# Issue slot of the second vector-table load in the prologue schedule of the fused two-block kernel

A Trainium2 kernel in Tile, reviewed for correctness before it was run.

## The reference

~~~python
import math
import jax, jax.numpy as jnp
from jax import lax
import numpy as np
D_MODEL = 2048
BATCH = 1
SEQ = 256
DEPTH = 1
HEAD_DIM = 128
D_MIX = D_MODEL
GLA_HEADS = D_MIX // 2 // HEAD_DIM
GLA_DK = HEAD_DIM // 2
GLA_DV = HEAD_DIM
GLA_RANK = 16
GLA_TAU = 16.0
GLA_CHUNK = 64
FOX_HEADS = D_MIX // 4 // HEAD_DIM
FOX_BLOCK = 128
MEM_HEADS = 4
MEM_TOKENS = 256
N_OUT_HEADS = GLA_HEADS + FOX_HEADS + MEM_HEADS
D_FF = 4 * D_MODEL
EPS = 1e-6
def _in_widths():
    return (
        GLA_HEADS * GLA_DK,
        GLA_HEADS * GLA_DK,
        GLA_HEADS * GLA_DV,
        GLA_HEADS * GLA_DV,
        GLA_RANK,
        FOX_HEADS * HEAD_DIM,
        FOX_HEADS * HEAD_DIM,
        FOX_HEADS * HEAD_DIM,
        FOX_HEADS * HEAD_DIM,
        FOX_HEADS,
        MEM_HEADS * HEAD_DIM,
        MEM_HEADS * HEAD_DIM,
    )
def _split_points():
    pts, acc = [], 0
    for w in _in_widths()[:-1]:
        acc += w
        pts.append(acc)
    return pts
def rms_norm(x, g):
    xf = x.astype(jnp.float32)
    y = xf * lax.rsqrt(jnp.mean(xf * xf, axis=-1, keepdims=True) + EPS)
    return (y * g.astype(jnp.float32)).astype(x.dtype)
def _heads(t, h):
    return t.reshape(t.shape[0], t.shape[1], h, -1).transpose(0, 2, 1, 3)
def gla_chunked(q, k, v, log_a):
    B, H, S, DK = q.shape
    DV = v.shape[-1]
    C = GLA_CHUNK
    n = S // C
    def to_chunks(t):
        return t.reshape(B, H, n, C, t.shape[-1]).transpose(2, 0, 1, 3, 4)
    qc = to_chunks(q * (DK ** -0.5))
    kc, vc, gc = to_chunks(k), to_chunks(v), to_chunks(log_a)
    causal = jnp.tril(jnp.ones((C, C), dtype=bool))[:, :, None]
    def step(state, xs):
        qi, ki, vi, gi = xs
        b = jnp.cumsum(gi.astype(jnp.float32), axis=2)
        inter = jnp.einsum('bhck,bhkv->bhcv', qi * jnp.exp(b), state)
        rel = b[:, :, :, None, :] - b[:, :, None, :, :]
        decay = jnp.exp(jnp.where(causal, rel, -jnp.inf))
        scores = jnp.einsum('bhik,bhijk,bhjk->bhij', qi.astype(jnp.float32), decay,
                            ki.astype(jnp.float32))
        intra = jnp.einsum('bhij,bhjv->bhiv', scores, vi.astype(jnp.float32))
        b_last = b[:, :, -1:, :]
        new_state = (jnp.exp(b_last[:, :, 0, :])[..., None] * state
                     + jnp.einsum('bhck,bhcv->bhkv', ki * jnp.exp(b_last - b),
                                  vi.astype(jnp.float32)))
        return new_state, inter + intra
    state0 = jnp.zeros((B, H, DK, DV), jnp.float32)
    _, out = lax.scan(step, state0, (qc, kc, vc, gc))
    return out.transpose(1, 2, 0, 3, 4).reshape(B, H, S, DV)
def forgetting_attention(q, k, v, log_f):
    B, H, S, D = q.shape
    scale = D ** -0.5
    c = jnp.cumsum(log_f.astype(jnp.float32), axis=-1)
    outs = []
    for i in range(S // FOX_BLOCK):
        q0, q1 = i * FOX_BLOCK, (i + 1) * FOX_BLOCK
        qb, kb, vb = q[:, :, q0:q1], k[:, :, :q1], v[:, :, :q1]
        logits = (jnp.einsum('bhqd,bhkd->bhqk', qb, kb).astype(jnp.float32) * scale
                  + c[:, :, q0:q1, None] - c[:, :, None, :q1])
        mask = (q0 + jnp.arange(FOX_BLOCK))[:, None] >= jnp.arange(q1)[None, :]
        p = jax.nn.softmax(jnp.where(mask, logits, -jnp.inf), axis=-1)
        outs.append(jnp.einsum('bhqk,bhkd->bhqd', p.astype(v.dtype), vb))
    return jnp.concatenate(outs, axis=2)
def first_inputs(seed: int = 0) -> dict:
    key = jax.random.key(seed)
    ks = jax.random.split(key, 20)
    n = jax.random.normal
    d_in = sum(_in_widths())
    return {
        "x": n(ks[0], (BATCH, SEQ, D_MODEL), jnp.float32),
        "mem": n(ks[1], (BATCH, MEM_TOKENS, D_MODEL), jnp.float32),
        "attn_norm_g": 1.0 + 0.02 * n(ks[2], (D_MODEL,), jnp.float32),
        "w_in": n(ks[3], (D_MODEL, d_in), jnp.float32) * D_MODEL ** -0.5,
        "gla_a_w2": n(ks[4], (GLA_RANK, GLA_HEADS * GLA_DK), jnp.float32) * GLA_RANK ** -0.5,
        "gla_a_b": 0.5 * n(ks[5], (GLA_HEADS * GLA_DK,), jnp.float32),
        "fox_f_b": 3.0 + 0.5 * n(ks[6], (FOX_HEADS,), jnp.float32),
        "fox_q_norm_g": 1.0 + 0.02 * n(ks[7], (HEAD_DIM,), jnp.float32),
        "fox_k_norm_g": 1.0 + 0.02 * n(ks[8], (HEAD_DIM,), jnp.float32),
        "mem_norm_g": 1.0 + 0.02 * n(ks[9], (D_MODEL,), jnp.float32),
        "w_mem_kv": n(ks[10], (D_MODEL, 2 * MEM_HEADS * HEAD_DIM), jnp.float32) * D_MODEL ** -0.5,
        "mem_q_norm_g": 1.0 + 0.02 * n(ks[11], (HEAD_DIM,), jnp.float32),
        "mem_k_norm_g": 1.0 + 0.02 * n(ks[12], (HEAD_DIM,), jnp.float32),
        "out_norm_g": 1.0 + 0.02 * n(ks[13], (N_OUT_HEADS * HEAD_DIM,), jnp.float32),
        "w_out": n(ks[14], (N_OUT_HEADS * HEAD_DIM, D_MODEL), jnp.float32) * (N_OUT_HEADS * HEAD_DIM) ** -0.5,
        "mlp_norm_g": 1.0 + 0.02 * n(ks[15], (D_MODEL,), jnp.float32),
        "w_up": n(ks[16], (D_MODEL, D_FF), jnp.float32) * D_MODEL ** -0.5,
        "w_down": n(ks[17], (D_FF, D_MODEL), jnp.float32) * D_FF ** -0.5,
    }
def first_block(x, mem, attn_norm_g, w_in, gla_a_w2, gla_a_b, fox_f_b, fox_q_norm_g,
              fox_k_norm_g, mem_norm_g, w_mem_kv, mem_q_norm_g, mem_k_norm_g,
              out_norm_g, w_out, mlp_norm_g, w_up, w_down):
    B, S, _ = x.shape
    h = x
    for _layer in range(DEPTH):
        xn = rms_norm(h, attn_norm_g)
        proj = xn @ w_in
        (gq, gk, gv, gg, ga, fq, fk, fv, fg, ff, mq, mg) = jnp.split(proj, _split_points(), axis=-1)
        log_a = jax.nn.log_sigmoid((ga @ gla_a_w2 + gla_a_b).astype(jnp.float32)) / GLA_TAU
        gla_o = gla_chunked(_heads(gq, GLA_HEADS), _heads(gk, GLA_HEADS),
                            _heads(gv, GLA_HEADS), _heads(log_a, GLA_HEADS))
        gla_o = gla_o.astype(x.dtype).transpose(0, 2, 1, 3)
        fq_h = rms_norm(_heads(fq, FOX_HEADS), fox_q_norm_g)
        fk_h = rms_norm(_heads(fk, FOX_HEADS), fox_k_norm_g)
        log_f = jax.nn.log_sigmoid((ff + fox_f_b).astype(jnp.float32)).transpose(0, 2, 1)
        fox_o = forgetting_attention(fq_h, fk_h, _heads(fv, FOX_HEADS), log_f)
        fox_o = fox_o.astype(x.dtype).transpose(0, 2, 1, 3)
        mn = rms_norm(mem, mem_norm_g)
        mk, mv = jnp.split(mn @ w_mem_kv, 2, axis=-1)
        mk = rms_norm(mk.reshape(B, mem.shape[1], MEM_HEADS, HEAD_DIM), mem_k_norm_g)
        mv = mv.reshape(B, mem.shape[1], MEM_HEADS, HEAD_DIM)
        mq_h = rms_norm(mq.reshape(B, S, MEM_HEADS, HEAD_DIM), mem_q_norm_g)
        m_logits = jnp.einsum('bshd,bmhd->bhsm', mq_h, mk).astype(jnp.float32) * HEAD_DIM ** -0.5
        m_p = jax.nn.softmax(m_logits, axis=-1)
        mem_o = jnp.einsum('bhsm,bmhd->bshd', m_p.astype(mv.dtype), mv)
        o = jnp.concatenate([gla_o, fox_o, mem_o], axis=2)
        o = rms_norm(o, out_norm_g.reshape(N_OUT_HEADS, HEAD_DIM)).reshape(B, S, -1)
        gate = jnp.concatenate([jax.nn.silu(gg), jax.nn.sigmoid(fg), jax.nn.sigmoid(mg)], axis=-1)
        h = h + (o * gate) @ w_out
        u = jax.nn.relu(rms_norm(h, mlp_norm_g) @ w_up)
        h = h + (u * u) @ w_down
    return h
N_MIXERS = 2
N_A_LAYERS = (DEPTH + N_MIXERS - 1) // N_MIXERS
N_B_LAYERS = DEPTH // N_MIXERS
HGRN_EXPAND = 128
HGRN_HEADS = D_MODEL // HGRN_EXPAND
HGRN_KEY_DIM = HGRN_HEADS * HGRN_EXPAND
HGRN_HEAD_V = D_MODEL // HGRN_HEADS
CHUNK = 64
CONV_WIDTH = 3
FFN_DIM = 5632
def rmsnorm(x, w):
    x32 = x.astype(jnp.float32)
    y = x32 * lax.rsqrt(jnp.mean(x32 * x32, axis=-1, keepdims=True) + EPS)
    return (y * w.astype(jnp.float32)).astype(x.dtype)
def dwconv3(z, w):
    L = z.shape[1]
    zp = jnp.pad(z, ((0, 0), (1, 1), (0, 0)))
    return w[0] * zp[:, :L] + w[1] * zp[:, 1:L + 1] + w[2] * zp[:, 2:]
def chunked_gated_recurrence(q, k, log_f, v):
    N, H, L, K = q.shape
    V = v.shape[-1]
    n_chunks = L // CHUNK
    def to_chunks(t):
        return t.reshape(N, H, n_chunks, CHUNK, t.shape[-1]).transpose(2, 0, 1, 3, 4)
    causal_in_chunk = jnp.tril(jnp.ones((CHUNK, CHUNK), dtype=bool))[:, :, None]
    def step(S, inp):
        qi, ki, gi, vi = inp
        b = jnp.cumsum(gi, axis=2)
        inter = jnp.einsum('nhtk,nhkv->nhtv', qi * jnp.exp(b), S)
        diff = b[:, :, :, None, :] - b[:, :, None, :, :]
        decay = jnp.exp(jnp.where(causal_in_chunk, diff, -jnp.inf))
        scores = jnp.einsum('nhtk,nhsk,nhtsk->nhts', qi, ki, decay)
        intra = jnp.einsum('nhts,nhsv->nhtv', scores, vi)
        b_last = b[:, :, -1]
        k_dec = ki * jnp.exp(b_last[:, :, None, :] - b)
        S_new = jnp.exp(b_last)[..., None] * S + jnp.einsum('nhck,nhcv->nhkv', k_dec, vi)
        return S_new, inter + intra
    S0 = jnp.zeros((N, H, K, V), jnp.float32)
    _, o = lax.scan(step, S0, (to_chunks(q), to_chunks(k), to_chunks(log_f), to_chunks(v)))
    return o.transpose(1, 2, 0, 3, 4).reshape(N, H, L, V)
def hgrn2_mixer(h, w_in, w_out, g_norm_w, lb_fwd, lb_bwd):
    B_, L, _ = h.shape
    K, D = HGRN_KEY_DIM, D_MODEL
    u = h @ w_in
    q, f_f, f_b, v, g = jnp.split(u, [K, 2 * K, 3 * K, 3 * K + D], axis=-1)
    q = jax.nn.silu(q)
    def gates(f_raw, lb):
        f = lb + (1.0 - lb) * jax.nn.sigmoid(f_raw.astype(jnp.float32))
        return 1.0 - f, jnp.log(f)
    k_f, lf_f = gates(f_f, lb_fwd)
    k_b, lf_b = gates(f_b, lb_bwd)
    def heads(t, d):
        return t.reshape(t.shape[0], L, HGRN_HEADS, d).transpose(0, 2, 1, 3).astype(jnp.float32)
    rev = lambda t: t[:, ::-1]
    qs = heads(jnp.concatenate([q, rev(q)], axis=0), HGRN_EXPAND)
    ks = heads(jnp.concatenate([k_f, rev(k_b)], axis=0), HGRN_EXPAND)
    ls = heads(jnp.concatenate([lf_f, rev(lf_b)], axis=0), HGRN_EXPAND)
    vs = heads(jnp.concatenate([v, rev(v)], axis=0), HGRN_HEAD_V)
    o = chunked_gated_recurrence(qs, ks, ls, vs)
    o = o[:B_] + o[B_:, :, ::-1]
    o = o.transpose(0, 2, 1, 3)
    gh = g.reshape(B_, L, HGRN_HEADS, HGRN_HEAD_V)
    o = rmsnorm(o, g_norm_w) * jax.nn.silu(gh.astype(jnp.float32))
    return o.reshape(B_, L, D).astype(h.dtype) @ w_out
def short_conv_mixer(h, w_in, w_conv, w_out):
    u = h @ w_in
    gate_b, gate_c, x_in = jnp.split(u, 3, axis=-1)
    z = dwconv3(gate_c * x_in, w_conv)
    return (gate_b * z) @ w_out
def conv_ffn(h, w_in, w_conv, w_out):
    up = dwconv3(h @ w_in, w_conv)
    gate, val = jnp.split(up, 2, axis=-1)
    return (jax.nn.silu(gate) * val) @ w_out
def second_inputs(seed: int = 0) -> dict:
    key = jax.random.key(seed)
    ks = jax.random.split(key, 16)
    D, K, F = D_MODEL, HGRN_KEY_DIM, FFN_DIM
    nrm = lambda k, shape, scale: jax.random.normal(k, shape, jnp.float32) * scale
    return {
        "x": nrm(ks[0], (BATCH, SEQ, D), 1.0),
        "hgrn_w_in": nrm(ks[1], (N_A_LAYERS, D, 3 * K + 2 * D), D ** -0.5),
        "hgrn_w_out": nrm(ks[2], (N_A_LAYERS, D, D), D ** -0.5),
        "hgrn_gnorm": 1.0 + nrm(ks[3], (N_A_LAYERS, HGRN_HEAD_V), 0.02),
        "hgrn_lower_bounds": nrm(ks[4], (2, N_A_LAYERS, K), 1.0),
        "sconv_w_in": nrm(ks[5], (N_B_LAYERS, D, 3 * D), D ** -0.5),
        "sconv_w_conv": nrm(ks[6], (N_B_LAYERS, CONV_WIDTH, D), CONV_WIDTH ** -0.5),
        "sconv_w_out": nrm(ks[7], (N_B_LAYERS, D, D), D ** -0.5),
        "ffn_w_in": nrm(ks[8], (DEPTH, D, 2 * F), D ** -0.5),
        "ffn_w_conv": nrm(ks[9], (DEPTH, CONV_WIDTH, 2 * F), CONV_WIDTH ** -0.5),
        "ffn_w_out": nrm(ks[10], (DEPTH, F, D), F ** -0.5),
        "norm_pre_mix": 1.0 + nrm(ks[11], (DEPTH, D), 0.02),
        "norm_post_mix": 1.0 + nrm(ks[12], (DEPTH, D), 0.02),
        "norm_pre_ffn": 1.0 + nrm(ks[13], (DEPTH, D), 0.02),
        "norm_post_ffn": 1.0 + nrm(ks[14], (DEPTH, D), 0.02),
    }
def second_block(x, hgrn_w_in, hgrn_w_out, hgrn_gnorm, hgrn_lower_bounds,
              sconv_w_in, sconv_w_conv, sconv_w_out,
              ffn_w_in, ffn_w_conv, ffn_w_out,
              norm_pre_mix, norm_post_mix, norm_pre_ffn, norm_post_ffn):
    lb = jnp.cumsum(jax.nn.softmax(hgrn_lower_bounds.astype(jnp.float32), axis=1), axis=1)
    lb = lb - lb[:, :1]
    for i in range(DEPTH):
        j = i // N_MIXERS
        h = rmsnorm(x, norm_pre_mix[i])
        if i % N_MIXERS == 0:
            m = hgrn2_mixer(h, hgrn_w_in[j], hgrn_w_out[j], hgrn_gnorm[j], lb[0, j], lb[1, j])
        else:
            m = short_conv_mixer(h, sconv_w_in[j], sconv_w_conv[j], sconv_w_out[j])
        x = x + rmsnorm(m, norm_post_mix[i])
        h = rmsnorm(x, norm_pre_ffn[i])
        x = x + rmsnorm(conv_ffn(h, ffn_w_in[i], ffn_w_conv[i], ffn_w_out[i]), norm_post_ffn[i])
    return x
def setup_inputs(seed=0):
    out = dict(first_inputs(seed))
    for name, value in second_inputs(seed + 1).items():
        if name != "x":
            out[name + "_2"] = value
    return out
def reference(
    x, mem, attn_norm_g, w_in, gla_a_w2, gla_a_b, fox_f_b, fox_q_norm_g, fox_k_norm_g,
    mem_norm_g, w_mem_kv, mem_q_norm_g, mem_k_norm_g, out_norm_g, w_out, mlp_norm_g, w_up,
    w_down, hgrn_w_in_2, hgrn_w_out_2, hgrn_gnorm_2, hgrn_lower_bounds_2, sconv_w_in_2,
    sconv_w_conv_2, sconv_w_out_2, ffn_w_in_2, ffn_w_conv_2, ffn_w_out_2, norm_pre_mix_2,
    norm_post_mix_2, norm_pre_ffn_2, norm_post_ffn_2,
):
    x = first_block(
        x, mem, attn_norm_g, w_in, gla_a_w2, gla_a_b, fox_f_b, fox_q_norm_g, fox_k_norm_g,
        mem_norm_g, w_mem_kv, mem_q_norm_g, mem_k_norm_g, out_norm_g, w_out, mlp_norm_g, w_up,
        w_down,
    )
    return second_block(
        x, hgrn_w_in_2, hgrn_w_out_2, hgrn_gnorm_2, hgrn_lower_bounds_2, sconv_w_in_2,
        sconv_w_conv_2, sconv_w_out_2, ffn_w_in_2, ffn_w_conv_2, ffn_w_out_2, norm_pre_mix_2,
        norm_post_mix_2, norm_pre_ffn_2, norm_post_ffn_2,
    )
_drawn_inputs = setup_inputs
def setup_inputs(seed=0):
    import zlib
    import numpy as np
    out = dict(_drawn_inputs(seed))
    spreads = {}
    factors = {'fox_q_norm_g': 8.0,
     'fox_k_norm_g': 8.0,
     'mem_norm_g': 6.067,
     'mem_q_norm_g': 8.0,
     'mem_k_norm_g': 8.0,
     'out_norm_g': 4.189,
     'hgrn_gnorm_2': 141.343,
     'norm_pre_mix_2': 15.488,
     'norm_post_mix_2': 29.932,
     'norm_pre_ffn_2': 4.294,
     'norm_post_ffn_2': 77.729,
     'mlp_norm_g': 3.337}
    for name, (base, spread) in spreads.items():
        noise = np.random.default_rng([zlib.crc32(name.encode()), seed]).standard_normal(out[name].shape)
        drawn = base * np.exp(spread * noise) if base else spread * noise
        out[name] = __import__('jax').numpy.asarray(drawn.astype(out[name].dtype))
    for name, factor in factors.items():
        out[name] = (out[name] * factor).astype(out[name].dtype)
    return out
~~~

## The kernel before

This version read memory that it had not written, or went out of bounds:

~~~text
RuntimeError: Attempt to read data for sbuf tensor vec_82 (id: 6) accessed memory that's uninitialized
~~~

Parts that the change does not touch are left out, as marked.

~~~python
from collections import deque
from contextlib import ExitStack
import concourse.bass as bass
import concourse.tile as tile
from concourse import mybir
from concourse._compat import with_exitstack
F32 = mybir.dt.float32
F32R = mybir.dt.float32r
U8 = mybir.dt.uint8
I32 = mybir.dt.int32
AF = mybir.ActivationFunctionType
ALU = mybir.AluOpType
AX = mybir.AxisListType
P = 128
S = 256
NT = 2
D = 2048
KD = D // P
DFF = 8192
FFN = 5632
EPS = 1e-6
BLK = 512
NEG = -1.0e30
V_ATTN, V_MEM, V_OUT, V_MLP, V_PMIX, V_PFFN = 0, 16, 32, 48, 64, 80
V_LB = 96
V_GLAB = 128
V_CONV = 132
V_FQ, V_FK, V_MQ, V_MK, V_GN, V_FB = 396, 397, 398, 399, 400, 401
V_N = 402
RAW_BUFS = 3
W_BUFS = 4
# ... lines 32 to 37 left out
class Stream:
# ... lines 39 to 53 left out
    def dma(self, upto):
        while self.n_dma < min(upto, len(self.tiles)):
            ap, n = self.tiles[self.n_dma]
            t = self.pool.tile([P, 2048], F32, tag="raw", name="raw", bufs=RAW_BUFS)
            if self.n_dma == 0:
                self.nc.sync.dma_start(out=t[:, :n // 2], in_=ap[:, :n // 2])
                self.nc.sync.dma_start(out=t[:, n // 2:n], in_=ap[:, n // 2:])
            else:
                self.nc.sync.dma_start(out=t[:, :n], in_=ap)
            self.raw[self.n_dma] = t
            self.n_dma += 1
    def ensure(self, upto):
        nc = self.nc
        while self.n_split < min(upto, len(self.units)):
# ... lines 68 to 70 left out
            h = self.pool.tile([P, 1024], F32R, tag="wh", name="wh", bufs=W_BUFS)
            l = self.pool.tile([P, 1024], F32R, tag="wl", name="wl", bufs=W_BUFS)
# ... lines 73 to 93 left out
def block_kernel(ctx: ExitStack, tc: tile.TileContext, a: dict, out: bass.AP):
    nc = tc.nc
    cst = ctx.enter_context(tc.tile_pool(name="cst", bufs=1))
    wp = ctx.enter_context(tc.tile_pool(name="wp", bufs=1))
    big = ctx.enter_context(tc.tile_pool(name="big", bufs=1))
    scr = ctx.enter_context(tc.tile_pool(name="scr", bufs=1))
    tk = ctx.enter_context(tc.tile_pool(name="tk", bufs=6))
    sm = ctx.enter_context(tc.tile_pool(name="sm", bufs=4))
    pg = ctx.enter_context(tc.tile_pool(name="pg", bufs=2, space=bass.MemoryType.PSUM))
    pt = ctx.enter_context(tc.tile_pool(name="pt", bufs=2, space=bass.MemoryType.PSUM))
    pa = ctx.enter_context(tc.tile_pool(name="pa", bufs=2, space=bass.MemoryType.PSUM))
# ... lines 105 to 153 left out
    def products(ps, t, act, k, w, o, first, last):
        need(lambda: (k, t) in act.ready, prio)
        xh = act.h[:, k, t * P:(t + 1) * P]
        xl = act.l[:, k, t * P:(t + 1) * P]
# ... lines 158 to 161 left out
    def gemm(act, kts, nblk, evac, apart=(), evac_t=None):
        ks = [4 * kt + i for kt in kts for i in range(4)]
        n = len(ks)
        for b in range(nblk):
            ps = [pg.tile([P, BLK], F32, tag=f"g{t}", name=f"g{t}") for t in range(NT)]
# ... lines 167 to 194 left out
    vec = cst.tile([P, V_N], F32, name="vec")
    ident = cst.tile([P, P], F32, name="ident")
    masks = cst.tile([P, 6, 64], U8, name="masks")
    cmasks = cst.tile([P, 6, 64], U8, name="cmasks")
    id64 = cst.tile([P, 64], F32, name="id64")
    cneg = cst.tile([P, P], F32, name="cneg")
    ones = cst.tile([P, 48], F32, name="ones")
    mhalf = cst.tile([P, 8], F32, name="mhalf")
    lb = cst.tile([P, 32], F32, name="lb")
    omlb = cst.tile([P, 32], F32, name="omlb")
    qg = cst.tile([P, 2], F32, name="qg")
    def tok(name):
        return tk.tile([P, BLK], F32, tag="tok", name=name)
    def consts():
        nc.gpsimd.memset(ident, 0.0)
        nc.gpsimd.affine_select(out=ident, in_=ident, pattern=[[-1, P]], compare_op=ALU.not_equal,
                                fill=1.0, base=0, channel_multiplier=1)
        nc.gpsimd.memset(cneg, 0.0)
        nc.gpsimd.affine_select(out=cneg, in_=cneg, pattern=[[-1, P]], compare_op=ALU.is_ge,
                                fill=NEG, base=0, channel_multiplier=1)
        nc.gpsimd.memset(ones, 1.0)
        nc.gpsimd.memset(mhalf, -0.5)
    def mask_consts():
        s1, s2 = tok("s1"), tok("s2")
        ip, ii, ix = (s1[:, i * 64:(i + 1) * 64].bitcast(I32) for i in range(3))
        xf, ge, xc = (s2[:, i * 64:(i + 1) * 64] for i in range(3))
        nc.gpsimd.iota(ip[0:64], pattern=[[0, 64]], base=0, channel_multiplier=1)
        nc.gpsimd.iota(ip[64:P], pattern=[[0, 64]], base=0, channel_multiplier=1)
        nc.gpsimd.iota(ii, pattern=[[1, 64]], base=0, channel_multiplier=0)
        yield
        nc.vector.tensor_tensor(out=id64, in0=ident[:, 0:64], in1=ident[:, 64:P], op=ALU.add)
        nc.vector.tensor_tensor(out=ix, in0=ip, in1=ii, op=ALU.bitwise_xor)
        nc.vector.tensor_tensor(out=ge, in0=ii, in1=ip, op=ALU.is_gt)
        nc.vector.tensor_copy(out=xf, in_=ix)
        nc.vector.tensor_tensor(out=xc, in0=xf, in1=ge, op=ALU.mult)
        yield
        for x, mk in ((xf, masks), (xc, cmasks)):
            for lv in range(6):
                nc.vector.tensor_scalar(out=ge, in0=x, scalar1=float(1 << lv), scalar2=None, op0=ALU.is_ge)
                nc.vector.scalar_tensor_tensor(out=mk[:, lv], in0=x, scalar=float(2 << lv), in1=ge,
                                               op0=ALU.is_lt, op1=ALU.mult)
                if lv % 2:
                    yield
    def vec_consts():
        lr = vec[:, V_LB:V_LB + 32]
        nc.vector.tensor_tensor(out=lb, in0=lr, in1=lr, op=ALU.subtract)
        nc.scalar.activation(out=lb, in_=lb, func=AF.Exp)
        nc.vector.reciprocal(out=omlb, in_=lb)
        nc.vector.tensor_tensor(out=lb, in0=lb, in1=omlb, op=ALU.mult)
        nc.vector.tensor_tensor(out=lb, in0=lb, in1=lb, op=ALU.subtract)
        nc.vector.tensor_scalar(out=omlb, in0=lb, scalar1=-1.0, scalar2=1.0, op0=ALU.mult, op1=ALU.add)
        for i, c in enumerate((V_FQ, V_MQ)):
            nc.vector.tensor_scalar(out=qg[:, i:i + 1], in0=vec[:, c:c + 1], scalar1=float(P) ** -0.5,
                                    scalar2=None, op0=ALU.mult)
    def rstd_of(ssq, n, width, tag):
        v = sm.tile([P, 8], F32, tag="v", name="v")
        r = sm.tile([P, 8], F32, tag=tag, name=tag)
        nc.vector.tensor_scalar(out=v[:, :n], in0=ssq, scalar1=1.0 / width, scalar2=EPS,
                                op0=ALU.mult, op1=ALU.add)
        nc.gpsimd.tensor_tensor(out=r[:, :n], in0=v[:, :n], in1=mhalf[:, :n], op=ALU.pow)
        return r
    def ssq_total(parts, nb):
        s = sm.tile([P, 8], F32, tag="ssq", name="ssq")
        nc.vector.tensor_reduce(out=s[:, :NT], in_=parts[:, :NT * nb].rearrange("p (t b) -> p t b", b=nb),
                                axis=AX.X, op=ALU.add)
        return s[:, :NT]
    def head_rms(xs, nh):
        n = nh * len(xs)
        s = sm.tile([P, 8], F32, tag="hs", name="hs")
        for i, x3 in enumerate(xs):
            sq3 = tok("sq")[:, :nh * P].rearrange("p (h e) -> p h e", e=P)
            nc.vector.tensor_tensor(out=sq3, in0=x3, in1=x3, op=ALU.mult)
            nc.vector.tensor_reduce(out=s[:, i * nh:(i + 1) * nh], in_=sq3, axis=AX.X, op=ALU.add)
        r = rstd_of(s[:, :n], n, P, "hr")
        yield
        yield
        for i, x3 in enumerate(xs):
            nc.vector.tensor_tensor(out=x3, in0=x3,
                                    in1=r[:, i * nh:(i + 1) * nh].unsqueeze(2).to_broadcast([P, nh, P]),
                                    op=ALU.mult)
    def transpose2(pool, srcs, f0):
        ps = pool.tile([P, 2, S], F32, tag="t", name="tp")
        for f in range(2):
            for t in range(NT):
                nc.tensor.transpose(ps[:, f, t * P:(t + 1) * P], srcs[t][:, (f0 + f) * P:(f0 + f + 1) * P], ident)
        return ps
    def split_out(ps, act, k0, gain=None, shared=False):
        if gain is None:
            nc.scalar.copy(out=act.h[:, k0:k0 + 2], in_=ps)
            nc.vector.tensor_tensor(out=act.l[:, k0:k0 + 2], in0=ps, in1=act.h[:, k0:k0 + 2].bitcast(F32),
                                    op=ALU.subtract)
        elif shared:
            g = vec[:, gain:gain + 1]
            nc.scalar.activation(out=act.h[:, k0:k0 + 2], in_=ps, func=AF.Copy, scale=g)
            nc.vector.scalar_tensor_tensor(out=act.l[:, k0:k0 + 2], in0=ps, scalar=g,
                                           in1=act.h[:, k0:k0 + 2].bitcast(F32), op0=ALU.mult, op1=ALU.subtract)
        else:
            for f in range(2):
                g = vec[:, gain + k0 + f:gain + k0 + f + 1]
                nc.scalar.activation(out=act.h[:, k0 + f], in_=ps[:, f], func=AF.Copy, scale=g)
            for f in range(2):
                g = vec[:, gain + k0 + f:gain + k0 + f + 1]
                nc.vector.scalar_tensor_tensor(out=act.l[:, k0 + f], in0=ps[:, f], scalar=g,
                                               in1=act.h[:, k0 + f].bitcast(F32), op0=ALU.mult, op1=ALU.subtract)
        act.ready.update((k0 + f, t) for f in range(2) for t in range(NT))
    def to_act(srcs, act, k0, gain=None, shared=False, wait=2):
        for _ in range(wait):
            yield
        for f0 in (0, 2):
            ps = transpose2(pt, srcs, f0)
            split_out(ps, act, k0 + f0, gain, shared)
            yield
    def block_t(src, b, t, act, gain):
        ps = pt.tile([P, 4, P], F32, tag="t", name="tp")
        for f in range(4):
            c = (4 * b + f) * P
            nc.tensor.transpose(ps[:, f], src[:, c:c + P], ident)
        hs = [act.h[:, 4 * b + f, t * P:(t + 1) * P] for f in range(4)]
        ls = [act.l[:, 4 * b + f, t * P:(t + 1) * P] for f in range(4)]
        gs = [vec[:, gain + 4 * b + f:gain + 4 * b + f + 1] for f in range(4)]
        for f in range(4):
            nc.scalar.activation(out=hs[f], in_=ps[:, f], func=AF.Copy, scale=gs[f])
        for f in range(4):
            nc.vector.scalar_tensor_tensor(out=ls[f], in0=ps[:, f], scalar=gs[f], in1=hs[f].bitcast(F32),
                                           op0=ALU.mult, op1=ALU.subtract)
            act.ready.add((4 * b + f, t))
    def new_act(region):
        return Act(big.tile([P, KD, S], F32R, tag=region + "h", name=region + "h"),
                   big.tile([P, KD, S], F32R, tag=region + "l", name=region + "l"))
    def load_chunk(src, c):
        r = scr.tile([P, 4, S], F32, tag=f"s{c}", name="ld")
        nc.sync.dma_start(out=r, in_=src[:, 4 * c:4 * c + 4])
        return r
    def split_in(act, chunk, k, gain):
        g = vec[:, gain + k:gain + k + 1]
        x = chunk[:, k % 4]
        nc.scalar.activation(out=act.h[:, k], in_=x, func=AF.Copy, scale=g)
        nc.vector.scalar_tensor_tensor(out=act.l[:, k], in0=x, scalar=g, in1=act.h[:, k].bitcast(F32),
                                       op0=ALU.mult, op1=ALU.subtract)
        act.ready.update((k, t) for t in range(NT))
    h = big.tile([P, NT, D], F32, tag="h", name="h")
    def scaled(ps, r, name):
        o = []
        for t in range(NT):
            x = tok(name)
            nc.scalar.activation(out=x, in_=ps[t], func=AF.Copy, scale=r[:, t:t + 1])
            o.append(x)
        return o
    def block_ssq(x, parts, i):
        j = tok("junk")
        nc.scalar.activation(out=j, in_=x, func=AF.Square, accum_out=parts[:, i:i + 1])
    def residual(b, ps, parts=None):
        c = slice(b * BLK, (b + 1) * BLK)
        for t in range(NT):
            nc.vector.tensor_tensor(out=h[:, t, c], in0=ps[t], in1=h[:, t, c], op=ALU.add)
            if parts is not None:
                block_ssq(h[:, t, c], parts, t * 4 + b)
        return [h[:, t, c] for t in range(NT)]
    def new_parts():
        return sm.tile([P, 8], F32, tag="parts", name="parts")
    with tc.manual_schedule():
        memT, xT = new_act("C"), new_act("B")
        nc.sync.dma_start(out=vec[:, 0:V_OUT], in_=a["vec"][:, 0:V_OUT])
        r = scr.tile([P, 4, S], F32, tag="s0", name="ld")
        nc.sync.dma_start(out=r[:, 0:2], in_=a["memT"][:, 0:2])
        st.dma(1)
        nc.sync.dma_start(out=r[:, 2:4], in_=a["memT"][:, 2:4])
        ch = [r, load_chunk(a["memT"], 1)]
        st.dma(2)
        ch.append(load_chunk(a["memT"], 2))
        st.dma(3)
        ch.append(load_chunk(a["memT"], 3))
        memtok = scr.tile([P, NT, D], F32, tag="o", name="memtok")
        consts()
        def split_mem():
            for k in range(KD):
                split_in(memT, ch[k // 4], k, V_MEM)
                yield
        prio.append(split_mem())
        adv(prio)
        adv(prio)
        w2 = tk.tile([48, BLK], F32, tag="w2", name="w2", bufs=1)
        rm, rx = [None], [None]
        def early():
            q = D // 2
            ss = [sm.tile([P, 8], F32, tag="parts", name="ssm") for _ in range(2)]
            rs = [rm, rx]
            chx = {}
            def load(dst, src, i):
                c = slice((i % 2) * q, (i % 2 + 1) * q)
                nc.sync.dma_start(out=dst[:, i // 2, c], in_=src[:, i // 2, c])
            def square(src, i, j):
                c = slice((i % 2) * q, (i % 2 + 1) * q)
                nc.scalar.activation(out=memtok[:, i // 2, c], in_=src[:, i // 2, c], func=AF.Square,
                                     accum_out=ss[j][:, i:i + 1])
                if i == 3:
                    rs[j][0] = rstd_of(ssq_total(ss[j], 2), NT, D, "rmx")
            def xload(c):
                chx[c] = load_chunk(a["xT"], c)
            plan = {}
            def at(step, f, *args):
                plan.setdefault(step, []).append((f, args))
            for i in range(4):
                at(3 + 3 * i, load, memtok, a["mem"], i)
                at(15 + i, square, memtok, i, 0)
                at(14 + 3 * i, xload, i)
                at(27 + 3 * i, load, h, a["x"], i)
                at(40 + i, square, h, i, 1)
                for f in range(4):
                    at(18 + 3 * i + f, split_in, xT, i, f)
            at(24, lambda: nc.sync.dma_start(out=vec[:, V_OUT:], in_=a["vec"][:, V_OUT:]))
            at(32, lambda: nc.sync.dma_start(out=w2[32:48], in_=a["gla_w2"]))
            masks_gen = mask_consts()
            for step in range(50):
                for f, args in plan.get(step, ()):
                    if f is split_in:
                        split_in(args[0], chx[args[1]], 4 * args[1] + args[2], V_ATTN)
                    else:
                        f(*args)
                if step >= 33:
                    next(masks_gen, None)
                yield
        bg.append(early())
        mkT = scr.tile([P, 4, S], F32, tag="s4", name="mkT")
        mv = scr.tile([P, NT, BLK], F32, tag="s5", name="mv", bufs=2)
        done = set()
        def qk_heads(toks, dst, gain, key):
            yield from head_rms([x.rearrange("p (h e) -> p h e", e=P) for x in toks], 4)
            yield
            yield
            for f0 in (0, 2):
                ps = transpose2(pt, toks, f0)
                nc.scalar.activation(out=dst[:, f0:f0 + 2], in_=ps, func=AF.Copy, scale=gain)
                yield
            done.add(key)
        def evac_mem(b, ps):
            if b == 0:
                def gen():
                    for _ in range(4):
                        yield
                    yield from qk_heads(scaled(ps, rm[0], "mk"), mkT, vec[:, V_MK:V_MK + 1], "mk")
                prio.append(gen())
            else:
                for t in range(NT):
                    nc.scalar.activation(out=mv[:, t], in_=ps[t], func=AF.Copy, scale=rm[0][:, t:t + 1])
        gemm(memT, range(4), 2, evac_mem)
        need(lambda: (KD - 1, 0) in xT.ready, bg)
        Ch = big.tile([P, 4, 1024], F32, tag="Ch", name="gla1")
        Cl = big.tile([P, 4, 1024], F32, tag="Cl", name="gla2")
        gT, gQ, gK = Ch[:, 0], Ch[:, 1], Ch[:, 2]
        gv = [Ch[:, 3].rearrange("p (t e) -> p t e", t=NT), Cl[:, 3].rearrange("p (t e) -> p t e", t=NT)]
        gAd = Cl[:, 0:2].rearrange("p a (h i) -> p a h i", i=P)
        gAo = Cl[:, 2].rearrange("p (h i) -> p h i", i=P)
        o = scr.tile([P, NT, D], F32, tag="o", name="o")
        fc = cst.tile([4, 2, S], F32, name="fc")
        def log_sigmoid(xs):
            for x, t1 in xs:
                nc.vector.scalar_tensor_tensor(out=t1, in0=x, scalar=-1.0, in1=x, op0=ALU.mult, op1=ALU.min)
            for x, t1 in xs:
                nc.scalar.activation(out=t1, in_=t1, func=AF.Exp)
            for x, t1 in xs:
                nc.scalar.activation(out=t1, in_=t1, func=AF.Ln, bias=ones[0:t1.shape[0], 0:1])
            for x, t1 in xs:
                nc.vector.scalar_tensor_tensor(out=x, in0=x, scalar=0.0, in1=t1, op0=ALU.min, op1=ALU.subtract)
        def small_block():
            wh, wl = st.next()
            sp = pa.tile([P, 2, S], F32, tag="t", name="sp")
            for k in range(KD):
                c = slice(k * 48, (k + 1) * 48)
                nc.tensor.matmul(sp[0:48, 0], lhsT=wh[:, c], rhs=xT.h[:, k], start=k == 0, stop=False)
                nc.tensor.matmul(sp[0:48, 0], lhsT=wh[:, c], rhs=xT.l[:, k], start=False, stop=False)
                nc.tensor.matmul(sp[0:48, 0], lhsT=wl[:, c], rhs=xT.h[:, k], start=False, stop=k == KD - 1)
            dg = tok("dg")
            for t in range(NT):
                nc.vector.tensor_scalar(out=dg[:, t * P:(t + 1) * P], in0=ident, scalar1=rx[0][:, t:t + 1],
                                        scalar2=None, op0=ALU.mult)
            gf = tok("gf")[:, 0:S]
            def gen():
                yield
                rb = pa.tile([P, 2, S], F32, tag="t", name="rb")
                nc.tensor.matmul(rb[0:48, 0], lhsT=ones, rhs=dg[:, 0:S], start=True, stop=True)
                yield
                rbs = tok("rbs")
                nc.scalar.copy(out=rbs[0:48, 0:S], in_=rb[0:48, 0])
                nc.vector.tensor_tensor(out=gf[0:48], in0=sp[0:48, 0], in1=rbs[0:48, 0:S], op=ALU.mult)
                yield
                yield
                for p2 in range(2):
                    ps = pa.tile([P, 2, S], F32, tag="t", name="zp")
                    for i in range(2):
                        p = 2 * p2 + i
                        nc.tensor.matmul(ps[:, i], lhsT=w2[32:48, p * P:(p + 1) * P], rhs=gf[32:48],
                                         start=True, stop=True)
                    yield
                    for i in range(2):
                        p = 2 * p2 + i
                        nc.vector.tensor_scalar(out=gT[:, p * S:(p + 1) * S], in0=ps[:, i],
                                                scalar1=vec[:, V_GLAB + p:V_GLAB + p + 1], scalar2=None, op0=ALU.add)
                z = fc[:, 0]
                nc.vector.tensor_scalar(out=z, in0=gf[0:4], scalar1=vec[0:4, V_FB:V_FB + 1], scalar2=None, op0=ALU.add)
                yield
                t0, t1, t2 = tok("t0"), tok("t1"), tok("t2")
                nc.scalar.preload_act_table_set("natural_log_exp_and_others")
                xs = [gT[:, hf * BLK:(hf + 1) * BLK] for hf in range(2)]
                log_sigmoid([(xs[0], t1), (xs[1], t2), (z, t0[0:4, 0:S])])
                yield
                for x in xs:
                    nc.scalar.activation(out=x, in_=x, func=AF.Exp, scale=1.0 / 16.0)
                nc.vector.memset(t0[0:4, S:2 * S], 0.0)
                nc.vector.tensor_tensor_scan(out=fc[:, 1], data0=z, data1=t0[0:4, S:2 * S], initial=0.0,
                                             op0=ALU.add, op1=ALU.add)
                nc.vector.tensor_copy(out=fc[:, 0], in_=fc[:, 1])
                nc.vector.tensor_scalar(out=fc[:, 1], in0=fc[:, 0], scalar1=-1.0, scalar2=None, op0=ALU.mult)
                vec_consts()
                yield
            bg.append(gen())
        fqT = scr.tile([P, 4, S], F32, tag="s0", name="fqT")
        fkT = scr.tile([P, 4, S], F32, tag="s1", name="fkT")
        fv = scr.tile([P, NT, BLK], F32, tag="s2", name="fv")
        gAc = scr.tile([P, NT, 8, 64], F32, tag="s3", name="gAc")
        mqT = [None]
        def feat_major(toks, dst, scale, key):
            yield
            for f0 in (0, 2):
                ps = transpose2(pt, toks, f0)
                nc.scalar.mul(out=dst[:, f0 * S:(f0 + 2) * S].rearrange("p (a t) -> p a t", a=2), in_=ps, mul=scale)
                yield
            done.add(key)
        def gla_scores(merge):
            pss = [pa.tile([P, NT, 4, 64], F32, tag="t", name="gs") for _ in range(2)]
            for t in range(NT):
                for i in range(4):
                    for c in range(2):
                        for e in range(2):
                            r = slice(64 * e, 64 * e + 64)
                            j = slice(i * S + t * P + c * 64, i * S + t * P + c * 64 + 64)
                            nc.tensor.matmul(pss[e][c * 64:c * 64 + 64, t, i], lhsT=gK[r, j], rhs=gQ[r, j],
                                             start=True, stop=True)
                if t == 0:
                    yield
            yield
            for e in range(2):
                for t in range(NT):
                    merge(gAc[:, t, e * 4:e * 4 + 4], pss[e][:, t])
        def diag_merge(dst, ps):
            nc.vector.tensor_tensor(out=dst, in0=ps, in1=id64.unsqueeze(1).to_broadcast([P, 4, 64]), op=ALU.mult)
        def level_merge(lv, mk):
            def f(dst, ps):
                nc.vector.copy_predicated(dst, mk[:, lv].unsqueeze(1).to_broadcast([P, 4, 64]), ps)
            return f
        def gla_gen():
            assert {0, 1} <= done
            nc.gpsimd.memset(gAd[64:P, :, :, 0:64], 0.0)
            yield from gla_scores(diag_merge)
            nc.vector.tensor_tensor(out=gQ, in0=gQ, in1=gT, op=ALU.mult)
            yield
            yield
            for lv in range(7):
                H = 1 << lv
                nb = 1024 // (2 * H)
                if lv < 6:
                    yield from gla_scores(level_merge(lv, cmasks))
                else:
                    pss = [pa.tile([P, NT, 4, 64], F32, tag="t", name="gs") for _ in range(2)]
                    for t in range(NT):
                        for i in range(4):
                            for e in range(2):
                                r, j = slice(64 * e, 64 * e + 64), i * S + t * P
                                nc.tensor.matmul(pss[e][0:64, t, i], lhsT=gK[r, j:j + 64], rhs=gQ[r, j + 64:j + P],
                                                 start=True, stop=True)
                    yield
                    for e in range(2):
                        for t in range(NT):
                            nc.scalar.copy(out=gAd[0:64, t, e * 4:e * 4 + 4, 64:P], in_=pss[e][0:64, t])
                x3, y3 = [(2 * H, nb), (1, H)], [(2 * H, nb), (0, H)]
                nc.vector.tensor_tensor(out=fap(gK, 0, x3), in0=fap(gK, 0, x3), in1=fap(gT, H, y3), op=ALU.mult)
                nc.vector.tensor_tensor(out=fap(gQ, H, x3), in0=fap(gQ, H, x3), in1=fap(gT, 0, y3), op=ALU.mult)
                b1 = [(2 * H, nb)]
                nc.vector.tensor_tensor(out=fap(gT, 0, b1), in0=fap(gT, 0, b1), in1=fap(gT, H, b1), op=ALU.mult)
                yield
                yield
            for c in range(2):
                r = slice(64 * c, 64 * c + 64)
                nc.scalar.copy(out=gAd[r, :, :, r], in_=gAc[r])
            pss = [pa.tile([P, 4, P], F32, tag="t", name="go") for _ in range(2)]
            for i in range(4):
                for e in range(2):
                    r0, c = 64 * e, i * S
                    nc.tensor.matmul(pss[e][:, i], lhsT=gK[r0:r0 + 64, c:c + P], rhs=gQ[r0:r0 + 64, c + P:c + S],
                                     start=True, stop=True)
            yield
            for e in range(2):
                nc.scalar.copy(out=gAo[:, e * 4:e * 4 + 4], in_=pss[e])
            yield
            yield
            yield
            assert "gv" in done
            for hg in range(2):
                ods = []
                for t in range(NT):
                    ps = pa.tile([P, 4, P], F32, tag="t", name="gov")
                    for i in range(4):
                        hd = hg * 4 + i
                        hd = 4 * (hd % 2) + hd // 2
                        e = slice(i * P, (i + 1) * P)
                        nc.tensor.matmul(ps[:, i], lhsT=gAd[:, t, hd], rhs=gv[hg][:, t, e], start=True, stop=t == 0)
                        if t == 1:
                            nc.tensor.matmul(ps[:, i], lhsT=gAo[:, hd], rhs=gv[hg][:, 0, e], start=False, stop=True)
                    od = o[:, t, hg * BLK:(hg + 1) * BLK].rearrange("p (h e) -> p h e", e=P)
                    yield
                    nc.scalar.copy(out=od, in_=ps)
# ... lines 606 to 609 left out
        def softmax_gen(qT, kT, v, ocol, fox):
            assert ({4, 5} if fox else {7, "mk"}) <= done
            for hp in range(2):
                for t in range(NT):
                    jn = S if (t == 1 or not fox) else P
                    ps = pa.tile([P, 2, S], F32, tag="t", name="lg")
# ... lines 616 to 627 left out
                    nm = sm.tile([P, 8], F32, tag="nm", name="nm")
# ... lines 629 to 636 left out
                    pT = pa.tile([P, 2, 2, P], F32, tag="t", name="pT")
# ... lines 638 to 645 left out
                    ov = pa.tile([P, 2, P], F32, tag="t", name="ov")
# ... lines 647 to 660 left out
        def evac_in(b, ps):
            if b == 0:
                need(lambda: rx[0] is not None, bg)
                prio.append(feat_major(scaled(ps, rx[0], "gq"), gQ, 0.125, 0))
                small_block()
# ... lines 666 to 674 left out
            elif b in (4, 5, 7):
                if b == 7:
                    mqT[0] = scr.tile([P, 4, S], F32, tag="s3", name="mqT")
                dst, gain = {4: (fqT, qg[:, 0:1]), 5: (fkT, vec[:, V_FK:V_FK + 1]), 7: (mqT[0], qg[:, 1:2])}[b]
                prio.append(qk_heads(scaled(ps, rx[0], "qk"), dst, gain, b))
                if b == 7:
# ... lines 681 to 685 left out
            else:
                if b == 8:
                    need(lambda: "gla" in done, bg)
                    oT[0] = new_act("C")
                if b == 10:
                    need(lambda: 1024 in done, bg)
                if b == 11:
                    need(lambda: 1536 in done, bg)
                g = []
                ob = (b - 8) * BLK
                for t in range(NT):
# ... lines 697 to 702 left out
                    g.append(s)
                prio.append(to_act(g, oT[0], (b - 8) * 4, V_OUT, wait=4))
        gemm(xT, range(4), 12, evac_in)
        drain(bg)
# ... lines 707 to 715 left out
        uh = big.tile([P, KD, S], F32R, tag="Ch", name="uh")
        ul = big.tile([P, KD, S], F32R, tag="Cl", name="ul")
# ... lines 718 to 742 left out
        o2 = scr.tile([P, NT, D], F32, tag="o", name="o2")
        hq = {}
        def hgrn_gen(g, qf, fb, v):
            f = scr.tile([P, 2, 512], F32, tag="s0", name="hf")
            K = scr.tile([P, 2, 512], F32, tag="s1", name="hK")
            Q = scr.tile([P, 2, 512], F32, tag="s2", name="hQ")
            A = scr.tile([P, 2, 4, P], F32, tag="s3", name="hA")
            qd = scr.tile([P, 2, 512], F32, tag="s4", name="qd")
# ... lines 751 to 769 left out
            Ac = tk.tile([P, 4, 64], F32, tag="hAc", name="hAc", bufs=1)
            ps = pa.tile([P, 4, 64], F32, tag="t", name="hs")
# ... lines 772 to 777 left out
            for lv in range(7):
                H = 1 << lv
                nb = 512 // (2 * H)
                kc = tk.tile([P, 512], F32, tag="kc", name="kc", bufs=2)
# ... lines 782 to 785 left out
                ps = pa.tile([P, 4, 64], F32, tag="t", name="hs")
# ... lines 787 to 815 left out
            ps = pa.tile([P, 4, P], F32, tag="t", name="hs")
# ... lines 817 to 825 left out
        def hgrn_tail(g, A, v):
            yield
            ps = pa.tile([P, 2, 2, P], F32, tag="t", name="ho")
# ... lines 829 to 842 left out
        def evac_hgrn(b, ps):
            g = b // 2
            if b < 16 and b % 2 == 0:
                if g >= 2:
                    need(lambda: ("hgrn", g - 2) in done, bg, tail)
                r = []
                for t in range(NT):
# ... lines 850 to 855 left out
            elif b < 16:
                bv = scr.tile([P, NT, BLK], F32, tag="s5", name="bv", bufs=2)
# ... lines 858 to 864 left out
            else:
                gb = b - 16
                need(lambda: ("hgrn", 2 * gb + 1) in done, bg, tail)
                if gb == 0:
                    oT2[0] = new_act("C")
# ... lines 870 to 881 left out
        m = scr.tile([P, NT, D], F32, tag="o", name="m")
        parts4 = new_parts()
        def post_gain(src):
            g = []
            for i in range(2):
                x = scr.tile([P, 1024], F32, tag="s5", name="pgain", bufs=2)
                nc.sync.dma_start(out=x, in_=src[i * 1024:(i + 1) * 1024].partition_broadcast(P))
                g.append(x)
            return g
# ... lines 891 to 906 left out
        def post_rstd(parts, t, tag):
            s = sm.tile([P, 8], F32, tag="ssq", name="ssq")
# ... lines 909 to 945 left out
        zh = big.tile([P, KD, S], F32R, tag="Ch", name="zh")
        zl = big.tile([P, KD, S], F32R, tag="Cl", name="zl")
        parts6 = new_parts()
        def conv(toks, y, c0, after):
            yield
            yield
            for f0 in (0, 2):
                ps = transpose2(pt, toks, f0)
                for i in range(2):
                    c = V_CONV + 88 + c0 + f0 + i
                    nc.scalar.activation(out=y[:, f0 + i], in_=ps[:, i], func=AF.Copy, scale=vec[:, c:c + 1])
                for i in range(2):
                    w = [vec[:, V_CONV + j * 88 + c0 + f0 + i:V_CONV + j * 88 + c0 + f0 + i + 1] for j in range(3)]
                    yy = y[:, f0 + i]
                    nc.vector.scalar_tensor_tensor(out=yy[:, 1:S], in0=ps[:, i, 0:S - 1], scalar=w[0],
# ... lines 961 to 965 left out
        def silu(y, f0):
            sg = scr.tile([P, 2, S], F32, tag="s4", name="sgz")
# ... lines 968 to 980 left out
        def evac_last_t(b, t, ps):
            r6, md = post_block(ps, b, t, pgf, parts6, fp, "r6")
            for i in range(4):
                post_add(i, t, r6, md if i == b else None)
                c = slice(i * BLK, (i + 1) * BLK)
                nc.sync.dma_start(out=out[t * P:(t + 1) * P, c], in_=h[:, t, c])
        for gi, grp in enumerate(fgroups):
            zT = Act(zh, zl)
            ys = {}
            def evac_ffn(b, ps):
                need(lambda: r5[0] is not None, bg)
                blk, val = grp[b // 2], b % 2
                y = scr.tile([P, 4, S], F32, tag=f"s{2 * (blk % 2) + val}", name="y")
# ... lines 994 to 1004 left out
            if gi == 0:
                fp = scr.tile([P, NT, D], F32, tag="o", name="fp")
# ... lines 1007 to 1011 left out
def _layout(inputs):
# ... lines 1013 to 1030 left out
    fb[0:4, 0] = g["fox_f_b"]
    vec = np.concatenate(
        [cols(g["attn_norm_g"]), cols(g["mem_norm_g"]), cols(g["out_norm_g"]), cols(g["mlp_norm_g"]),
         cols(g["norm_pre_mix_2"][0]), cols(g["norm_pre_ffn_2"][0]),
# ... lines 1035 to 1043 left out
    return {
# ... lines 1045 to 1057 left out
        "x": tokm(g["x"]),
        "vec": vec,
        "gla_w2": g["gla_a_w2"],
        "post_mix": g["norm_post_mix_2"][0],
        "post_ffn": g["norm_post_ffn_2"][0],
    }
def kernel(**inputs):
# ... lines 1065 to 1071 left out
    for name, v in _layout(inputs).items():
        v = _np.ascontiguousarray(v)
        arrays[f"in_{name}"] = v
        args[name] = nc.dram_tensor(f"in_{name}", v.shape, _mybir.dt.from_np(v.dtype), kind="ExternalInput").ap()
    out = nc.dram_tensor("out_0", (S, D), F32, kind="ExternalOutput").ap()
# ... lines 1077 to 1081 left out
~~~

## The change

The small per-feature constants live in one SBUF tile, `vec`, which is filled in two parts. The columns needed for the first input splits arrive at the start, and the rest arrive from the step plan in `early()`. The change issues that second load at step 8 of the plan instead of step 24. The remaining gains, biases and convolution taps are then queued before the memory-key path and everything after it uses them, while the load still overlaps the first GEMM.

~~~diff
--- before.py
+++ after.py
@@ -401,9 +401,9 @@
                 at(27 + 3 * i, load, h, a["x"], i)
                 at(40 + i, square, h, i, 1)
                 for f in range(4):
                     at(18 + 3 * i + f, split_in, xT, i, f)
-            at(24, lambda: nc.sync.dma_start(out=vec[:, V_OUT:], in_=a["vec"][:, V_OUT:]))
+            at(8, lambda: nc.sync.dma_start(out=vec[:, V_OUT:], in_=a["vec"][:, V_OUT:]))
             at(32, lambda: nc.sync.dma_start(out=w2[32:48], in_=a["gla_w2"]))
             masks_gen = mask_consts()
             for step in range(50):
                 for f, args in plan.get(step, ()):
~~~

## The check

The check is the build for the chip, then a run in the instruction-level simulator with its race detector on. The run must end, and the outputs must be finite and agree with the reference within bounds. The ways it can end:

A. it passes
B. a data race: two accesses to the same memory (SBUF, PSUM or DRAM) that nothing orders, a PSUM bank conflict among them
C. a semaphore race: a wait that different increments can meet, or an increment or clear that is not ordered with a wait and can change what the wait sees
D. deadlock or hang: instructions wait on each other for ever, whether the build finds the cycle, the simulator stops, or the run times out
E. NaN or inf turns up in an output or on the way
F. wrong values: finite, but they differ from the reference by more than the check allows
G. a read of memory that was never written or still holds another tile's data, or an access out of bounds
H. the build refuses the kernel: no space, an operand or instruction that the hardware rules do not allow, or a check of the builder such as low-precision accumulation
I. the chip stops the program with an error

## The review, before the run

**What failed before.** A reader traced before its writer gets no dependency on it and reads unwritten bytes. The prologue loads `vec[:, 0:V_OUT]`, which is columns 0 to 31. `split_in` uses only `V_MEM` (16 to 31) and `V_ATTN` (0 to 15), so those reads are covered.

The first reader beyond column 31 is the key path in `evac_mem`: `qk_heads(scaled(ps, rm[0], "mk"), mkT, vec[:, V_MK:V_MK + 1], "mk")`, column 399. It reads the gain after four yields, then two in `head_rms`, then two more. If `bg` moves about one step per tick, `scaled` near step 19 puts that read near step 23, just before step 24. That matches the reported failure on `vec`.

**Is step 8 early enough?** The bound does not depend on the hidden pacing in `gemm`.
- `scaled` slices `rm[0]`, which stays `None` until `square(memtok, 3, 0)` runs at step 15 + 3 = 18.
- If step 18 had not run, tracing would stop on `None[...]`. The earlier version built and reached the simulator, so step 18 precedes `scaled`, and `scaled` precedes the `V_MK` read.
- The plan runs in step order, so step 8 is traced before step 18. Every `V_MK` read now follows the load, and Tile adds the wait.

**Other readers of the late columns.** `V_GLAB`, `V_FB` and `vec_consts` sit in `small_block`'s generator. It starts after `need(lambda: rx[0] is not None, bg)`, which means step 43. `V_OUT`, `V_MLP`, `V_PMIX`, `V_PFFN` and `V_CONV` are used later still. The two column ranges meet at `V_OUT` and together cover all 402 columns.

**New ordering hazards.**
- The load writes columns 32 and up, and the reads already traced use columns 0 to 31, so there is no overlap.
- Even if tracking were coarse, the write would wait only on splits whose chunk DMAs are already earlier on the sync queue. No cycle forms.
- `vec` is a single-use `cst` tile, so no slot wait arises.
- The transfer is 128 × 370 × 4 bytes, about 189 KB. It delays the following `memtok` and weight loads, but that is timing only.

**Neighbours in the plan.**
- `w2` loads at step 32, and its reader comes after step 43. Safe.
- The x chunks load at steps 14, 17, 20 and 23 and are split from 18, 21, 24 and 27. Each load precedes its split.
- The mask generator starts at step 33 and needs about nine advances, so it finishes before step 43.
- `square` on `h` writes its junk output into `memtok` at steps 40 to 43, before `o` is first written in the same slot.
- `ssq_total(ss[j], 2)` reads four accumulator columns, and all four are written.

**PSUM and initialisation elsewhere.**
- The pools take 4 + 2 + 2 = 8 banks.
- `gla_scores` gives each row group its own tile through `pss[e]`, so different row tiles do not write one bank.
- All four quadrants of `gAd` are written: a memset, the level-6 copy, and two diagonal copies.
- Accumulation groups sharing a bank are opened and closed one after another.

**Numerics.** The change moves no arithmetic. `lb` works out to zero, which is right with one layer. `log_sigmoid` uses the stable form.

**Least trust.** The earlier run stopped early, so later generators never executed in it, and several bodies are not shown. A second order-dependent read could remain. One candidate is `qg`, written by `vec_consts` in `bg` and read from block 4. Four GEMM blocks separate the two, so it looks safe.

Chances: A 0.75, B 0.03, C 0.01, D 0.03, E 0.02, F 0.06, G 0.08, H 0.01, I 0.01.

Forecast: A

## The result

The version passed the check.

## Why

**What the two versions settle.** They differ in one step number. With the load of `vec[:, V_OUT:]` at step 24, the run stopped on "Attempt to read data for sbuf tensor vec_82 (id: 6) accessed memory that's uninitialized". With the load at step 8, the check passed. The late load was therefore the fault in the earlier version, and no other fault that the check can see remains.

**Which read was early.** The message names the tensor but not the reader, so the reader is found by elimination.
- The prologue loads columns 0 to 31 with `vec[:, 0:V_OUT]`. `split_in` uses `V_MEM` (16 to 31) and `V_ATTN` (0 to 15), which that load covers.
- Before the second GEMM stands `need(lambda: (KD - 1, 0) in xT.ready, bg)`. The split of feature tile 15 (`i` = 3, `f` = 3) is at step 18 + 9 + 3 = 30. Everything traced after that line already followed step 24.
- In the code shown, the one reader of a late column that can come earlier is the memory-key path, with `vec[:, V_MK:V_MK + 1]`, column 399.

In the manual schedule the written order stands. A read traced before the load gets no dependency on it. The load is instead ordered after the read.

**Why step 8 holds.** `scaled(ps, rm[0], "mk")` slices `rm[0]`, which is `None` until `square(memtok, 3, 0)` at step 15 + 3 = 18. The earlier version was traced to its end and reached the simulator, so step 18 came before `scaled`. The gain is read four yields after `scaled`: two in `head_rms` and two in `qk_heads`. Step 8 precedes step 18, so the load is traced first and Tile makes the activation wait for it.

Being early on the sync queue would not be enough. The Trainium skill's page "DMA: Bandwidth & Descriptors" says that bytes count as landed only when the full semaphore increment has arrived. Tile's wait supplies that.

**What did not break.**
- The load writes columns 32 to 401, while reads traced before it touch 0 to 31.
- `vec` is one tile of the `cst` pool, so no slot is contended.
- The load reads only the DRAM table and depends on no later step, so moving it earlier closes no cycle. Its 128 × 370 × 4 = 189,440 bytes can delay the loads queued behind it, which costs time only.
- `w2` keeps step 32. Its reader is in `small_block`, after `need(lambda: rx[0] is not None, bg)`, hence after step 43.

**How near the edge it is.**
- Any step up to 18 keeps the load ahead of the `V_MK` read by the argument above; of these, step 8 was run. Steps 19 to 23 depend on how `gemm` advances `prio` and `bg`, in lines left out above; not run.
- Shortening the key path by dropping yields would move the gain read earlier, though never before step 18; not run with either load position.
- Moving the memory squares earlier would fill `rm[0]` at an earlier step and so weaken the bound; not run.

**Not settled.** The exact tick of the `V_MK` read is not shown, and neither is the output error margin. The estimate of "near step 23" rests on pacing that cannot be seen.

## On a chip

The Trainium skill's page "ScalarE: Activation LUTs" reports `exp` off by up to 165 ULP on trn2, measured over [1, 2), so the `Exp` steps may give a slightly different error on the chip; whether the simulator models those tables is not shown. Nothing shown measures the time gained or lost by issuing the 189,440-byte load earlier.

## The review in hindsight

The forecast was right. The deciding step was to bound the order without the hidden pacing: "If step 18 had not run, tracing would stop on `None[...]`." Together with the fact that the earlier version reached the simulator, this puts step 8 before every `V_MK` read.

One statement is loosely worded: "The earlier run stopped early, so later generators never executed in it". Generators run while the kernel is traced, and the review had itself noted that the earlier version "built and reached the simulator". What stopped early was the simulation of the instructions, so later reads were unproven in the run but their order was already fixed.

The review closed the other readers of the late `vec` columns mainly by `rx[0]` at step 43; the code gives a simpler bound. The line `need(lambda: (KD - 1, 0) in xT.ready, bg)` forces step 30 before any of the second GEMM is traced, so of the readers shown only the memory-key path could have come before the old load. That line does not settle the order of `qg`, which `vec_consts` writes during the second GEMM; the review was right to name it as a doubt, and the pass answers it.

## What to carry to other kernels

When code from several generators is interleaved by hand, compare the place where each load is traced with the place where its first reader is traced; a read traced ahead of its load gets no wait for that load. Look for a value that both sides must pass through, such as a `None` filled at a known step, because it bounds the order even when the pacing is hidden. When a table is loaded in parts, list the readers of each column range and find the earliest one. After moving a load, check also that it overwrites nothing that a reader traced after it still needs and that it depends on nothing later.
